# Rank sums of the first routing half move to another PSUM bank, and the tensor engine's routing tail is reordered

A Trainium2 kernel in raw Bass, reviewed for correctness before it was run.

## The reference

~~~python
import math
import jax, jax.numpy as jnp
from jax import lax
import numpy as np
D_MODEL = 1024
BATCH = 1
SEQ = 1024
DEPTH = 1
CHUNK = 64
Q_BLOCK = 128
EPS = 1e-6
N_HEADS = 8
QK_NOPE = 64
QK_ROPE = 32
QK_HEAD = QK_NOPE + QK_ROPE
V_HEAD = 64
Q_LORA = 256
KV_LORA = 128
ROPE_THETA = 10000.0
ATTN_WIDTH = N_HEADS * V_HEAD
SSM_WIDTH = 256
SSM_GROUP = 16
SSM_GROUPS = SSM_WIDTH // SSM_GROUP
SSM_STATE = 64
DT_MIN = 1e-3
DT_MAX = 1e-1
CONV_WIDTH = 256
CONV_K = 31
MIX_WIDTH = ATTN_WIDTH + SSM_WIDTH + CONV_WIDTH
IN_SIZES = [Q_LORA, KV_LORA, QK_ROPE, SSM_WIDTH, CONV_WIDTH, CONV_WIDTH]
IN_PROJ = sum(IN_SIZES)
IN_SPLITS = [int(v) for v in np.cumsum(IN_SIZES)[:-1]]
N_EGROUPS = 4
EXP_PER_GROUP = 8
N_EXPERTS = N_EGROUPS * EXP_PER_GROUP
TOP_K = 2
D_FF_E = 512
MOE_BLOCK = 128
kernel_name = "hybrid_mla_s5_conformer_hmoe"
def rms_norm(x, w, eps=EPS):
    xf = x.astype(jnp.float32)
    y = xf * lax.rsqrt(jnp.mean(xf * xf, -1, keepdims=True) + eps)
    return (y * w.astype(jnp.float32)).astype(x.dtype)
def layer_norm(x, w, b, eps=1e-5):
    xf = x.astype(jnp.float32)
    mu = jnp.mean(xf, -1, keepdims=True)
    var = jnp.mean(jnp.square(xf - mu), -1, keepdims=True)
    y = (xf - mu) * lax.rsqrt(var + eps) * w.astype(jnp.float32) + b.astype(jnp.float32)
    return y.astype(x.dtype)
def rotary(x, cos, sin):
    x1, x2 = jnp.split(x, 2, axis=-1)
    return jnp.concatenate([x1 * cos - x2 * sin, x1 * sin + x2 * cos], axis=-1)
def mla_mixer(c_q, c_kv, k_pe, cos, sin, q_a_norm, w_uq, kv_a_norm, w_ukv, q_norm, k_norm):
    B, L, _ = c_q.shape
    q = (rms_norm(c_q, q_a_norm) @ w_uq).reshape(B, L, N_HEADS, QK_HEAD)
    kv = (rms_norm(c_kv, kv_a_norm) @ w_ukv).reshape(B, L, N_HEADS, QK_NOPE + V_HEAD)
    k_nope, v = kv[..., :QK_NOPE], kv[..., QK_NOPE:]
    k = jnp.concatenate([k_nope, jnp.broadcast_to(k_pe[:, :, None, :], (B, L, N_HEADS, QK_ROPE))], -1)
    q = rms_norm(q, q_norm)
    k = rms_norm(k, k_norm)
    cos = cos.astype(q.dtype)
    sin = sin.astype(q.dtype)
    q = jnp.concatenate([q[..., :QK_NOPE], rotary(q[..., QK_NOPE:], cos, sin)], -1)
    k = jnp.concatenate([k[..., :QK_NOPE], rotary(k[..., QK_NOPE:], cos, sin)], -1)
    q = q.transpose(0, 2, 1, 3)
    k = k.transpose(0, 2, 1, 3)
    v = v.transpose(0, 2, 1, 3)
    scale = QK_HEAD ** -0.5
    chunk_id = jnp.arange(L) // CHUNK
    neg = jnp.finfo(jnp.float32).min
    outs = []
    for i in range(L // Q_BLOCK):
        q0 = i * Q_BLOCK
        kv_len = q0 + Q_BLOCK
        s = jnp.einsum('bhqd,bhkd->bhqk', q[:, :, q0:kv_len], k[:, :, :kv_len]).astype(jnp.float32) * scale
        mask = chunk_id[None, :kv_len] <= chunk_id[q0:kv_len, None]
        s = jnp.where(mask, s, neg)
        p = jax.nn.softmax(s, axis=-1).astype(v.dtype)
        outs.append(jnp.einsum('bhqk,bhkd->bqhd', p, v[:, :, :kv_len]))
    o = jnp.concatenate(outs, axis=1)
    return o.reshape(B, L, ATTN_WIDTH)
def s5_mixer(u, lam_re, lam_im, b_re, b_im, c_re, c_im, d_skip, log_dt, w_glu):
    B, L, _ = u.shape
    f32 = jnp.float32
    lam = lax.complex(lam_re.astype(f32), lam_im.astype(f32))
    dt = jnp.exp(log_dt.astype(f32))[:, None]
    lam_bar = jnp.exp(lam * dt)
    b_mat = lax.complex(b_re.astype(f32), b_im.astype(f32))
    b_bar = ((lam_bar - 1.0) / lam)[..., None] * b_mat
    c_mat = lax.complex(c_re.astype(f32), c_im.astype(f32))
    ug = u.astype(f32).reshape(B, L, SSM_GROUPS, SSM_GROUP)
    bu = jnp.einsum('blgc,gpc->blgp', ug.astype(jnp.complex64), b_bar)
    a = jnp.broadcast_to(lam_bar, bu.shape)
    def combine(e1, e2):
        a1, b1 = e1
        a2, b2 = e2
        return a1 * a2, a2 * b1 + b2
    _, xs = lax.associative_scan(combine, (a, bu), axis=1)
    y = jnp.einsum('blgp,gcp->blgc', xs, c_mat).real + d_skip.astype(f32) * ug
    y = y.reshape(B, L, SSM_WIDTH)
    z = jax.nn.gelu(y)
    out = z * jax.nn.sigmoid(z @ w_glu.astype(f32))
    return out.astype(u.dtype)
def conv_mixer(a, g, dw_w, dw_b, ln_w, ln_b):
    u = a * jax.nn.sigmoid(g)
    u = jnp.pad(u, ((0, 0), (CONV_K - 1, 0), (0, 0)))
    y = lax.conv_general_dilated(u, dw_w[:, None, :].astype(u.dtype), window_strides=(1,),
                                 padding='VALID', dimension_numbers=('NWC', 'WIO', 'NWC'),
                                 feature_group_count=CONV_WIDTH)
    y = layer_norm(y + dw_b.astype(y.dtype), ln_w, ln_b)
    return jax.nn.silu(y)
def grouped_experts(xf, expert_id, gates, w1, w3, w2):
    N, D = xf.shape
    A = N * TOP_K
    flat_e = expert_id.reshape(A)
    flat_tok = jnp.repeat(jnp.arange(N, dtype=jnp.int32), TOP_K)
    flat_gate = gates.reshape(A)
    order = jnp.argsort(flat_e)
    e_sorted = flat_e[order]
    counts = jnp.bincount(flat_e, length=N_EXPERTS)
    padded = (counts + MOE_BLOCK - 1) // MOE_BLOCK * MOE_BLOCK
    pad_end = jnp.cumsum(padded)
    pad_start = pad_end - padded
    start = jnp.cumsum(counts) - counts
    dest = pad_start[e_sorted] + jnp.arange(A, dtype=jnp.int32) - start[e_sorted]
    n_rows = (A + MOE_BLOCK - 1) // MOE_BLOCK * MOE_BLOCK + N_EXPERTS * MOE_BLOCK
    n_blocks = n_rows // MOE_BLOCK
    row_tok = jnp.full((n_rows,), N, jnp.int32).at[dest].set(flat_tok[order])
    row_gate = jnp.zeros((n_rows,), flat_gate.dtype).at[dest].set(flat_gate[order])
    block_e = jnp.minimum(jnp.searchsorted(pad_end, jnp.arange(n_blocks, dtype=pad_end.dtype) * MOE_BLOCK,
                                           side='right'), N_EXPERTS - 1)
    x_pad = jnp.concatenate([xf, jnp.zeros((1, D), xf.dtype)], axis=0)
    x_rows = x_pad[row_tok].reshape(n_blocks, MOE_BLOCK, D)
    def expert_block(args):
        xb, e = args
        hb = jax.nn.silu(xb @ w1[e]) * (xb @ w3[e])
        return hb @ w2[e]
    y_rows = lax.map(expert_block, (x_rows, block_e)).reshape(n_rows, D)
    y_rows = y_rows * row_gate[:, None].astype(y_rows.dtype)
    return jax.ops.segment_sum(y_rows, row_tok, num_segments=N + 1)[:N]
def hier_moe(h, w_grp, b_grp, w_exp, b_exp, w1, w3, w2):
    B, L, D = h.shape
    xf = h.reshape(B * L, D)
    N = xf.shape[0]
    rows = jnp.arange(N)
    grp_logits = (xf @ w_grp).astype(jnp.float32) + b_grp.astype(jnp.float32)
    p_grp = jax.nn.softmax(grp_logits, axis=-1)
    g_sel = jnp.argmax(grp_logits, axis=-1)
    exp_logits = ((xf @ w_exp).astype(jnp.float32) + b_exp.astype(jnp.float32)).reshape(N, N_EGROUPS, EXP_PER_GROUP)
    p_in = jax.nn.softmax(exp_logits[rows, g_sel], axis=-1)
    top_p, top_i = lax.top_k(p_in, TOP_K)
    top_p = top_p / jnp.sum(top_p, axis=-1, keepdims=True)
    gates = p_grp[rows, g_sel][:, None] * top_p
    expert_id = (g_sel[:, None] * EXP_PER_GROUP + top_i).astype(jnp.int32)
    y = grouped_experts(xf, expert_id, gates, w1, w3, w2)
    return y.reshape(B, L, D)
def setup_inputs(seed: int = 0) -> dict:
    key = jax.random.key(seed)
    ks = iter(jax.random.split(key, 40))
    f32 = jnp.float32
    def nrm(shape, scale):
        return jax.random.normal(next(ks), shape, f32) * scale
    def gain(shape):
        return 1.0 + 0.01 * jax.random.normal(next(ks), shape, f32)
    Lr = DEPTH
    x = jax.random.normal(next(ks), (BATCH, SEQ, D_MODEL), f32)
    offsets = jax.random.randint(next(ks), (BATCH, 1), 0, 8192, jnp.int32)
    positions = offsets + jnp.arange(SEQ, dtype=jnp.int32)[None, :]
    n_idx = jnp.arange(SSM_STATE, dtype=f32)
    lam_re = -0.5 + 0.01 * jax.random.normal(next(ks), (Lr, SSM_GROUPS, SSM_STATE), f32)
    lam_im = math.pi * n_idx + 0.01 * jax.random.normal(next(ks), (Lr, SSM_GROUPS, SSM_STATE), f32)
    log_dt = jax.random.uniform(next(ks), (Lr, SSM_GROUPS), f32, math.log(DT_MIN), math.log(DT_MAX))
    return {
        "x": x,
        "positions": positions,
        "mix_norm": gain((Lr, D_MODEL)),
        "w_in": nrm((Lr, D_MODEL, IN_PROJ), D_MODEL ** -0.5),
        "q_a_norm": gain((Lr, Q_LORA)),
        "w_uq": nrm((Lr, Q_LORA, N_HEADS * QK_HEAD), Q_LORA ** -0.5),
        "kv_a_norm": gain((Lr, KV_LORA)),
        "w_ukv": nrm((Lr, KV_LORA, N_HEADS * (QK_NOPE + V_HEAD)), KV_LORA ** -0.5),
        "q_norm": gain((Lr, QK_HEAD)),
        "k_norm": gain((Lr, QK_HEAD)),
        "ssm_lam_re": lam_re,
        "ssm_lam_im": lam_im,
        "ssm_b_re": nrm((Lr, SSM_GROUPS, SSM_STATE, SSM_GROUP), (2 * SSM_GROUP) ** -0.5),
        "ssm_b_im": nrm((Lr, SSM_GROUPS, SSM_STATE, SSM_GROUP), (2 * SSM_GROUP) ** -0.5),
        "ssm_c_re": nrm((Lr, SSM_GROUPS, SSM_GROUP, SSM_STATE), (2 * SSM_STATE) ** -0.5),
        "ssm_c_im": nrm((Lr, SSM_GROUPS, SSM_GROUP, SSM_STATE), (2 * SSM_STATE) ** -0.5),
        "ssm_d": nrm((Lr, SSM_GROUPS, SSM_GROUP), 0.5),
        "ssm_log_dt": log_dt,
        "ssm_w_glu": nrm((Lr, SSM_WIDTH, SSM_WIDTH), SSM_WIDTH ** -0.5),
        "conv_dw_w": nrm((Lr, CONV_K, CONV_WIDTH), CONV_K ** -0.5),
        "conv_dw_b": nrm((Lr, CONV_WIDTH), 0.01),
        "conv_ln_w": gain((Lr, CONV_WIDTH)),
        "conv_ln_b": nrm((Lr, CONV_WIDTH), 0.01),
        "out_norm": gain((Lr, MIX_WIDTH)),
        "w_out": nrm((Lr, MIX_WIDTH, D_MODEL), MIX_WIDTH ** -0.5),
        "ffn_norm": gain((Lr, D_MODEL)),
        "w_grp": nrm((Lr, D_MODEL, N_EGROUPS), D_MODEL ** -0.5),
        "b_grp": nrm((Lr, N_EGROUPS), 0.01),
        "w_exp": nrm((Lr, D_MODEL, N_EXPERTS), D_MODEL ** -0.5),
        "b_exp": nrm((Lr, N_EXPERTS), 0.01),
        "w1": nrm((Lr, N_EXPERTS, D_MODEL, D_FF_E), D_MODEL ** -0.5),
        "w3": nrm((Lr, N_EXPERTS, D_MODEL, D_FF_E), D_MODEL ** -0.5),
        "w2": nrm((Lr, N_EXPERTS, D_FF_E, D_MODEL), D_FF_E ** -0.5),
    }
def reference(x, positions, mix_norm, w_in, q_a_norm, w_uq, kv_a_norm, w_ukv, q_norm, k_norm,
              ssm_lam_re, ssm_lam_im, ssm_b_re, ssm_b_im, ssm_c_re, ssm_c_im, ssm_d, ssm_log_dt, ssm_w_glu,
              conv_dw_w, conv_dw_b, conv_ln_w, conv_ln_b, out_norm, w_out,
              ffn_norm, w_grp, b_grp, w_exp, b_exp, w1, w3, w2):
    inv_freq = ROPE_THETA ** (-jnp.arange(0, QK_ROPE, 2, dtype=jnp.float32) / QK_ROPE)
    ang = positions.astype(jnp.float32)[..., None] * inv_freq
    cos = jnp.cos(ang)[:, :, None, :]
    sin = jnp.sin(ang)[:, :, None, :]
    for l in range(DEPTH):
        h = rms_norm(x, mix_norm[l])
        proj = h @ w_in[l]
        c_q, c_kv, k_pe, u_ssm, conv_a, conv_g = jnp.split(proj, IN_SPLITS, axis=-1)
        y_attn = mla_mixer(c_q, c_kv, k_pe, cos, sin, q_a_norm[l], w_uq[l], kv_a_norm[l], w_ukv[l],
                           q_norm[l], k_norm[l])
        y_ssm = s5_mixer(u_ssm, ssm_lam_re[l], ssm_lam_im[l], ssm_b_re[l], ssm_b_im[l], ssm_c_re[l],
                         ssm_c_im[l], ssm_d[l], ssm_log_dt[l], ssm_w_glu[l])
        y_conv = conv_mixer(conv_a, conv_g, conv_dw_w[l], conv_dw_b[l], conv_ln_w[l], conv_ln_b[l])
        g = out_norm[l]
        y = jnp.concatenate([
            rms_norm(y_attn, g[:ATTN_WIDTH]),
            rms_norm(y_ssm, g[ATTN_WIDTH:ATTN_WIDTH + SSM_WIDTH]),
            rms_norm(y_conv, g[ATTN_WIDTH + SSM_WIDTH:]),
        ], axis=-1)
        x = x + y @ w_out[l]
        x = x + hier_moe(rms_norm(x, ffn_norm[l]), w_grp[l], b_grp[l], w_exp[l], b_exp[l],
                         w1[l], w3[l], w2[l])
    return x
_drawn_inputs = setup_inputs
def setup_inputs(seed=0):
    import zlib
    import numpy as np
    out = dict(_drawn_inputs(seed))
    spreads = {}
    factors = {'mix_norm': 3.291,
     'q_a_norm': 4.456,
     'kv_a_norm': 3.151,
     'q_norm': 4.241,
     'k_norm': 5.335,
     'ssm_lam_re': 8.0,
     'conv_dw_b': 4.287,
     'conv_ln_w': 4.404,
     'conv_ln_b': 8.0,
     'out_norm': 3.437,
     'ffn_norm': 3.24,
     'b_grp': 5.56,
     'b_exp': 4.213}
    for name, (base, spread) in spreads.items():
        noise = np.random.default_rng([zlib.crc32(name.encode()), seed]).standard_normal(out[name].shape)
        drawn = base * np.exp(spread * noise) if base else spread * noise
        out[name] = __import__('jax').numpy.asarray(drawn.astype(out[name].dtype))
    for name, factor in factors.items():
        out[name] = (out[name] * factor).astype(out[name].dtype)
    return out
~~~

## The kernel before

This version passed the check below.

Parts that the change does not touch are left out, as marked.

~~~python
from contextlib import ExitStack
import numpy as np
import concourse.bass as bass
from concourse import mybir
ALU = mybir.AluOpType
ACT = mybir.ActivationFunctionType
F32 = mybir.dt.float32
F32R = mybir.dt.float32r
I32 = mybir.dt.int32
U32 = mybir.dt.uint32
AX = mybir.AxisListType.X
P = 128
EPS = 1e-6
LN_EPS = 1e-5
LINKS = 13
PI = float(np.pi)
TWO_PI_SAFE = 6.2831850
TWO_PI_HI = 6.28125
TWO_PI_LO = 2.0 * PI - TWO_PI_HI
ROUND = 1.5 * 2.0 ** 23
ROUND16 = 1.5 * 2.0 ** 7
NEG = -3.0e38
SKIP_ROW = float(1 << 20)
def build(nc, x, positions, mix_norm, w_in, q_a_norm, w_uq, kv_a_norm, w_ukv, q_norm, k_norm,
          lam_re, lam_im, b_re, b_im, c_re, c_im, d_skip, log_dt, w_glu,
          dw_w, dw_b, ln_w, ln_b, out_norm, w_out,
          ffn_norm, w_grp, b_grp, w_exp, b_exp, w1, w3, w2, out):
    T, D = x.shape[1], x.shape[2]
    NT, KC = T // P, D // P
    QL, KL = q_a_norm.shape[1], kv_a_norm.shape[1]
    QH = q_norm.shape[1]
    H = w_uq.shape[2] // QH
    RD, ND = QH - QH // 3 * 2, QH // 3 * 2
    HR = RD // 2
    VD = w_ukv.shape[2] // H - ND
    G, S = lam_re.shape[1], lam_re.shape[2]
    C = b_re.shape[3]
    SW, CW, TAPS = G * C, dw_w.shape[2], dw_w.shape[1]
    NPAIR = G // 2
    STEP = P // C
    NJ = T // STEP
    EG, NE = w_grp.shape[2], w_exp.shape[2]
    EPG = NE // EG
    FF = w1.shape[3]
    FC = FF // P
    OVF = 2 * T // P
    NBLK = NE + OVF
    FIRST_OV = 2
    NS = NE + FIRST_OV
    ROUTE = ((0, NT // 2), (NT // 2, NT))
    RANK_BANK = (4, 2)
    assert (T, D, NT, KC, QH, RD, ND, VD) == (1024, 1024, 8, 8, 96, 32, 64, 64)
    assert STEP == NT and NJ == P and SW == CW == 256 and S == 64 and 2 * C == 32
    CQ0, CKV0, KPE0, U0, A0, G0 = 0, QL, QL + KL, QL + KL + RD, QL + KL + RD + SW, QL + KL + RD + SW + CW
    NIN = G0 + CW
    SCALE = float(QH) ** -0.5
    AW = H * VD
    with ExitStack() as ctx:
        def sb(name, shape, dt=F32):
            return ctx.enter_context(nc.sbuf_tensor(name, shape, dt))[tuple(slice(0, n) for n in shape)]
        def sem(name):
            return ctx.enter_context(nc.semaphore(name))
        WORDS = 50300
        OHT0 = 48960
        base = -(-nc.sbuf_base // 32) * 32
        arena = sb("arena", [P, WORDS])
        assert nc.sbuf_base == base + 4 * WORDS
        def at(off, *dims, parts=P):
            n = int(np.prod(dims))
            assert off + n <= WORDS
            v = arena[0:parts, off:off + n]
            if len(dims) == 2:
                return v.rearrange("p (a b) -> p a b", b=dims[1])
            if len(dims) == 3:
                return v.rearrange("p (a b c) -> p a b c", b=dims[1], c=dims[2])
            if len(dims) == 4:
                return v.rearrange("p (a b c d) -> p a b c d", b=dims[1], c=dims[2], d=dims[3])
            return v
        def own(name, off, a, b, dt):
            t_ = nc.alloc_sbuf_tensor_at(name, [P, a * b], dt, offset=base + 4 * off)
            return t_[:, :].rearrange("p (a b) -> p a b", b=b)
        hT = at(0, KC, NT, P)
        win = at(8192, KC, NIN)
        PADW = T + TAPS - 1
        upad = at(17664, 2, PADW)
        cqT = at(19772, 2, T)
        ckvT = at(21820, T)
        kpe = at(22844, NT, RD)
        S0, YT0 = 23104, 44096
        xin = [at((S0, S0 + 2048, S0 + 4096, YT0 + 2048)[k], 2, D) for k in range(4)]
        wuq = at(S0 + 2048, 2, H * QH)
        wglu = at(S0 + 3584, 2, SW)
        utok = at(S0 + 4096, G, STEP, C)
        U = at(S0 + 6144, G, NJ)
        toep = at(S0 + 8192, G, P)
        WT = at(S0 + 10240, 2, NPAIR, P)
        CL = at(S0 + 12288, 2, NPAIR, STEP + 1, C)
        W = at(S0 + 14592, 2, NPAIR, STEP, C)
        cosj = at(S0 + 16640, NPAIR, NJ)
        sinj = at(S0 + 17664, NPAIR, NJ)
        decay = at(S0 + 18688, NPAIR, NJ)
        Bz = at(S0 + 19712, 2, NPAIR, 2, C)
        CTt = at(S0 + 20224, 2, NPAIR, C)
        C2 = at(S0 + 20480, 2, P)
        Bb = at(S0 + 20736, 2, NPAIR, C)
        Hk = at(YT0, NPAIR, STEP, C, parts=2 * C)
        Braw = at(YT0 + 1024, 2, NPAIR, C)
        kst = at(YT0 + 1280, NT, RD)
        sigT = at(19772, 2, T)
        sqc = [at(49216, T), at(S0 + 19712, T), at(16384, T)]
        cacc = at(YT0 + 2048, 2, T)
        wukv = at(48192, H * (ND + VD))
        tmp = at(49216, 1024)
        Vrot = at(S0 + 4096, 2, NPAIR, NJ)
        Zs = at(S0 + 10240, 2, NPAIR, NJ)
        Xp = at(S0 + 4096, 2, NPAIR, NJ)
        yssm = at(S0 + 16736, NT, SW)
        zT = at(S0 + 6144, 2, T)
        sout = at(S0 + 12640, NT, SW)
        y_squares = at(S0 + 18784, NT, SW)
        cperm = at(S0 + 14592, 2, NT, P)
        ctok = at(S0 + 14688, NT, CW)
        yTr = own("yT_raw", YT0, 4, NT * P, F32)
        yT = yTr.rearrange("p c (i j) -> p c i j", j=P)
        qraw = at(0, NT, H * QH)
        kraw = at(6144, NT, H * ND)
        vtok = at(10240, NT, H * VD)
        qn = [at(14336 + 768 * b, NT, QH) for b in range(2)]
        kn = [at(14336 + 1536, NT, QH), at(48192, NT, QH)]
        sqq = [at(14336 + 1280 * b, H, QH) for b in range(2)]
        sqk = [at(14336 + 1280 * b + 768, H, ND) for b in range(2)]
        rot = at(14336 + 2304, 2, NT, RD)
        rot_dve = at(14336 + 2816, 2, NT, RD)
        qT = [at(S0 + 1024 * b, T) for b in range(2)]
# ... lines 135 to 138 left out
        OC = AW // P
# ... lines 140 to 149 left out
        EW = KC * FF
# ... lines 151 to 223 left out
        psum = ctx.enter_context(nc.psum_tensor("psum", [P, 8, 512], F32))
        kpe_d = nc.dram_tensor("kpe_scratch", [T, RD], F32).ap()
        h2_d = nc.dram_tensor("h2_scratch", [T, D], F32).ap()
        orms_d = nc.dram_tensor("orms_scratch", [T, 1], F32).ap()
# ... lines 228 to 249 left out
        oT_high, y_out_filled, y_out_saved = sems("oT_high y_out_filled y_out_saved")
        fnorm_in, ranks_saved, wr_scaled, x2T_filled, x2T_saved = sems("fnorm_in ranks_saved wr_scaled x2T_filled x2T_saved")
        q_turned, k_turned, qT_saved, kT_saved = sems("q_turned k_turned qT_saved kT_saved")
        s_filled, s_masked, s_max, p_ready, pT_filled = sems("s_filled s_masked s_max p_ready pT_filled")
# ... lines 254 to 274 left out
        X_IN = (x01_in, x23_in, x45_in, x67_in)
        W13_IN, W2_IN = ((w1_a_in, w3_a_in), (w1_b_in, w3_b_in)), (w2_a_in, w2_b_in)
        FILLED = (a_filled, b_filled)
        ROWS_IN, Y_OUT = (rows_a_in, rows_b_in), (y_a_out, y_b_out)
        H2_OUT = (h2_a_stored, h2_b_stored)
        F_XT = lambda i, k: 2 * i + k + 4 * (2 * i // NT)
        F_AG = lambda half, m: (NT + 4) * half + NT + m
        F_U = lambda i: 2 * NT + 8 + i
        F_LAT = lambda half, m: 3 * NT + 8 + 2 * m + half
        F_SSQ = 3 * NT + 14
        F_QKV = lambda i, k: F_SSQ + 1 + 4 * i + k
        R_P1, R_P2, R_C, R_W, R_H, R_U, R_V, R_CONV, R_Y, R_GLU = range(10)
        F_Z = lambda c, b: F_QKV(NT - 1, 3) + 1 + 2 * c + b
        STEPS = H * NT
        ORDER = [i for k in range(NT // 4) for i in (NT - 1 - 2 * k, NT - 2 - 2 * k, 2 * k + 1, 2 * k)]
        tile_of = [ORDER[n % NT] for n in range(STEPS)]
        PAIRS = STEPS // 2
        fills_of = [i // 4 + 1 for i in tile_of]
        first_fill = [sum(fills_of[:n]) for n in range(STEPS + 1)]
        FILLS = first_fill[STEPS]
# ... lines 295 to 298 left out
        Y_PIECE_AT = {STEPS - 2 * NT + n: k for k, n in enumerate((1, 2, 4, 6, 8, 10, 11, 12))}
        HEAD_BANK = 7
        Y_SUM_AT = {NT - 1: 0, NT + 1: 1, 3 * NT + 1: 2, 3 * NT + 3: 3}
        Y_TURN_AT = {NT * (3 + k // 4) + 6 + k % 4: k for k in range(NT)}
        def next_part(n):
            return (n // NT + 1, n % NT - 2) if n // NT + 1 < H and 2 <= n % NT <= 5 else None
        PIECES = len(Y_PIECE_AT)
# ... lines 306 to 644 left out
        def _(act):
# ... lines 646 to 758 left out
            SQUARED_BEHIND = {1: (0,), 2: (1,), 4: (2,), 5: (3,), 6: (4, 5), 7: (6, 7)}
# ... lines 760 to 813 left out
            def exponentials(n):
# ... lines 815 to 818 left out
                L = (i + 1) * P
# ... lines 820 to 854 left out
            def gate_exponentials(part):
                i0, i1 = ROUTE[part]
                act.wait_ge(expg_in, part + 1)
                act.activation(expg[:, i0:i1], expg[:, i0:i1], ACT.Exp).then_inc(expg_done, 1)
                act.wait_ge(expe_in, part + 1)
                act.activation(expe[:, i0:i1], expe[:, i0:i1], ACT.Exp).then_inc(expe_done, 1)
            for i in range(NT):
# ... lines 862 to 867 left out
                act.activation(x2T.rearrange("p (k c) n -> p k (c n)", k=2), psum[:, 4:6, :], ACT.Copy).then_inc(x2T_saved, 1)
                if i == ROUTE[0][1]:
                    gate_exponentials(0)
            gate_exponentials(1)
# ... lines 872 to 960 left out
        def _(dve):
# ... lines 962 to 974 left out
            M_, A_, S_ = ALU.mult, ALU.add, ALU.subtract
# ... lines 976 to 1302 left out
                if n % 2 == 1:
                    save_ohT(n // 2)
                if n - 1 in Y_PIECE_AT:
                    rest_y_piece(Y_PIECE_AT[n - 1])
            save_o(PAIRS - 1)
            def out_bank(i):
                return psum[:, 2 * (i % 2):2 * (i % 2) + 2, :]
            dve.wait_ge(x_again, 16)
            for i in range(NT):
                if i == NT - 2:
                    dve.wait_ge(x_again, 32)
                dve.wait_ge(y_out_filled, i + 1)
                xi = x2[:, i, :].rearrange("p (a n) -> p a n", a=2)
                dve.tensor_tensor(xi, xi, out_bank(i), A_).then_inc(y_out_saved, 1)
                dve.wait_ge(oT_high, i + 1)
                for c in range(OC):
                    part = oTh[:, c].rearrange("p (i j) -> p j i", i=NT)[:, 16 * i:16 * i + 16, :]
                    last = dve.tensor_tensor(oTl[:, c].rearrange("p (i j) -> p j i", i=NT)[:, 16 * i:16 * i + 16, :],
                                             psum[:, 4 + i % 4, c * P:(c + 1) * P].rearrange("p (j i) -> p j i", i=NT),
                                             part.bitcast(F32), S_)
                last.then_inc(oT_saved, 1)
                if i < OC:
                    dve.wait_ge(wo_high, i + 1)
                    dve.scalar_tensor_tensor(wOl[:, i, :], wOr[:, i, :], normc[:, KC + i:KC + i + 1],
                                             wOh[:, i, :].bitcast(F32), M_, S_).then_inc(wo_split, 1)
            dve.wait_ge(scratch_in, 32)
            dve.wait_ge(fnorm_in, 16)
            def save_logits(i):
                dve.wait_ge(lg_filled, i + 1)
                dve.wait_ge(x2_rms, i + 1)
                dve.scalar_tensor_tensor(lg[:, i, :], psum[:, 6 + i % 2, 0:EG + NE], st[:, 104 + i:105 + i], brow[:, :],
                                         M_, A_).then_inc(lg_saved, 1)
            def choose(part):
                i0, i1 = ROUTE[part]
                n_t = i1 - i0
                gl, el = lg[:, i0:i1, 0:EG], lg[:, i0:i1, EG:EG + NE].rearrange("p t (g k) -> p t g k", g=EG)
                og, eg, gmx, t_, a1, a2 = (v_[:, i0:i1] for v_ in (ohg, expg, gm, rt, m1, m2))
                e1, e2, h1, h2_, dif, sl = (v_[:, i0:i1] for v_ in (es, es2, oh[0], oh[1], expe, sel))
                def over(a, n_):
                    return a.unsqueeze(2).to_broadcast([P, n_t, n_])
                def first_max(hot, top, x_, n_):
                    link(dve.reduce_max(top, x_, AX))
                    tt(hot, x_, over(top, n_), ALU.is_equal)
                    tt(hot, hot, wrank[:, 8 - n_:8].unsqueeze(1).to_broadcast([P, n_t, n_]), M_)
                    link(dve.reduce_max(t_, hot, AX))
                    tt(hot, hot, over(t_, n_), ALU.is_equal)
                dve.wait_ge(lg_saved, i1)
                first_max(og, gmx, gl, EG)
                tt(eg, gl, over(gmx, EG), S_)
                dve.sem_inc(expg_in, 1)
                tt(sl, el, og.unsqueeze(3).to_broadcast([P, n_t, EG, EPG]), M_)
                link(dve.reduce_sum(e1, sl.rearrange("p t g k -> p t k g"), AX))
                first_max(h1, a1, e1, EPG)
                flat2 = "p t k -> p (t k)"
                stt(e2.rearrange(flat2), h1.rearrange(flat2), -1e30, e1.rearrange(flat2), M_, A_)
                first_max(h2_, a2, e2, EPG)
                tt(dif, a2, a1, S_)
                dve.sem_inc(expe_in, 1)
                for k in range(2):
                    tt(pick[k][:, i0:i1].rearrange("p t (g k) -> p t g k", g=EG), og.unsqueeze(3).to_broadcast([P, n_t, EG, EPG]),
                       (h1, h2_)[k].unsqueeze(2).to_broadcast([P, n_t, EG, EPG]), M_)
                tt(both[:, i0:i1], pick[0][:, i0:i1], pick[1][:, i0:i1], A_)
                dve.sem_inc(picks_ready, 1)
                if part == 0:
                    link(dve.memset(prior[:, 0, :], 0.0))
                for i in range(i0, i1):
                    tt(prior[:, i + 1, :], prior[:, i, :], both[:, i, :], A_)
                dve.sem_inc(picks_ready, 1)
                dve.wait_ge(expg_done, part + 1)
                link(dve.reduce_sum(t_, eg, AX))
                dve.wait_ge(expe_done, part + 1)
                ts(a1, dif, 1.0, None, A_)
                tt(t_, t_, a1, M_)
                link(dve.reciprocal(gate[:, 0, i0:i1], t_))
                tt(gate[:, 1, i0:i1], gate[:, 0, i0:i1], dif, M_)
            def place(part):
                i0, i1 = ROUTE[part]
                n_t = i1 - i0
                every = [P, 2, n_t, NE]
                pk, wk = picks[:, :, i0:i1], work[:, :, i0:i1]
                order, bk, rw, f0 = (v_[:, :, i0:i1] for v_ in (order_, nth, row, first))
                vt, vg = val[:, 0, :, i0:i1], val[:, 1, :, i0:i1]
                dve.wait_ge(ranks_filled, part + 1)
                tt(wk, pk, psum[:, RANK_BANK[part], 0:n_t * NE].rearrange("p (t e) -> p t e", e=NE).unsqueeze(1).to_broadcast(every), M_)
                dve.sem_inc(ranks_saved, 1)
                link(dve.reduce_sum(order, wk, AX))
                ts(bk, order, 63.5, 1.0 / P, S_, M_)
                ts(bk, bk, ROUND, None, A_)
                ts(bk, bk, ROUND, None, S_)
                stt(rw, bk, -float(P), order, M_, A_)
                ts(f0, bk, 0.0, None, ALU.is_equal)
                tt(vt, f0, tokf[:, i0:i1].unsqueeze(1).to_broadcast([P, 2, n_t]), M_)
                tt(vg, f0, gate[:, :, i0:i1], M_)
                for n in range(2):
                    tt(blkval[:, :, i0:i1, n, :], pk, val[:, n, :, i0:i1].unsqueeze(3).to_broadcast(every), M_)
                for k in range(2):
                    tt(rowhot[:, k, i0:i1, :], iota_j[:, :].unsqueeze(1).to_broadcast([P, n_t, P]),
                       rw[:, k].unsqueeze(2).to_broadcast([P, n_t, P]), ALU.is_equal)
                    dve.sem_inc(slots_ready, 1)
            def save_table(c0, c1, bank):
                v_ = psum[:, bank, 0:2 * (c1 - c0)].rearrange("p (v b) -> p v b", v=2)
                half = P // 2
                ts(tabi[:, c0:c1:2, 0], v_[:, 0, 0::2], SKIP_ROW, None, A_)
                if c0 == 0:
                    dve.sem_inc(tab_ready, 1)
                for to, src in ((slice(0, half), slice(half, P)), (slice(half, P), slice(0, half))):
                    ts(tabi[to, c0 + 1:c1:2, 0], v_[src, 0, 1::2], SKIP_ROW, None, A_)
                    link(dve.tensor_copy(tabf[to, c0 + 1:c1:2, 1], v_[src, 1, 1::2]))
                link(dve.tensor_copy(tabf[:, c0:c1:2, 1], v_[:, 1, 0::2]))
            ts(tokf[:, :], toki[:, :], -SKIP_ROW, None, A_)
            def rest_w13(k, b, e, halves=(0, 1)):
                for h in halves:
                    c = slice(h * KC // 2, (h + 1) * KC // 2)
                    dve.wait_ge(W13H_READY[k], 2 * e + (h + 1))
                    dve.tensor_tensor(w13l[b][k][:, c, :], w13[b][k][:, c, :], w13h[k][:, c, :].bitcast(F32),
                                      S_).then_inc(W13_SPLIT[k], 1)
            def normalize(i):
                dve.wait_ge(x2_rms, i + 1)
                if i >= 2:
                    dve.wait_ge(H2_OUT[i % 2], 16 * (i // 2))
                qc = "p (q c) -> p q c"
                dve.scalar_tensor_tensor(h2[i % 2].rearrange("p (c q) -> p q c", c=KC), x2[:, i, :].rearrange(qc, c=KC),
                                         st[:, 104 + i:105 + i], fnorm.rearrange(qc, c=KC), M_, M_).then_inc(h2_ready, 1)
            for i in range(NT):
                dve.wait_ge(out_filled, i + 1)
                xi = x2[:, i, :].rearrange("p (a n) -> p a n", a=2)
                if i == 0:
                    dve.wait_ge(y_out_saved, NT)
                dve.scalar_tensor_tensor(xi, out_bank(i), st[:, 120 + i:121 + i], xi, M_, A_).then_inc(x2_ready, 1)
                if i >= 1:
                    normalize(i - 1)
                    save_logits(i - 1)
                if i == ROUTE[0][1]:
                    choose(0)
                if i == ROUTE[0][1] + 1:
                    place(0)
            normalize(NT - 1)
            save_logits(NT - 1)
            choose(1)
            place(1)
            ts(nov, psum[:, 3, 0:NE], 63.5, 1.0 / P, A_, M_)
            ts(nov, nov, ROUND, None, A_)
            ts(nov, nov, ROUND + 1.0, 0.0, S_, ALU.max)
            dve.wait_ge(tab_filled, 2)
            save_table(0, NE, 1)
            dve.sem_inc(tab_ready, 1)
            def rest_heT(e):
                dve.wait_ge(heTh_saved, e + 1)
                dve.tensor_tensor(heTl.rearrange("p c n -> p (c n)"), psum[:, 2, :],
                                  heTh.rearrange("p c n -> p (c n)").bitcast(F32), S_).then_inc(heT_saved, 1)
            def rest_xgT(e):
                dve.wait_ge(xgTh_saved, e + 1)
                dve.tensor_tensor(xgTl.rearrange("p c n -> p (c n)"), psum[:, 3:5, :].rearrange("p k n -> p (k n)"),
                                  xgTh.rearrange("p c n -> p (c n)").bitcast(F32), S_).then_inc(xgT_saved, 1)
            def rest_w2(b, e):
                for h in range(2):
                    c = slice(h * FC // 2, (h + 1) * FC // 2)
                    dve.wait_ge(w2h_ready, 2 * e + (h + 1))
                    dve.tensor_tensor(w2l[b][:, c, :], w2s[b][:, c, :], w2h[:, c, :].bitcast(F32), S_).then_inc(w2_split, 1)
            def hidden(e):
                dve.wait_ge(silu_e, e + 1)
                dve.wait_ge(b_filled, e + 1)
                qc = "p (q c) -> p q c"
                dve.tensor_tensor(he.rearrange("p (c q) -> p q c", c=FC), sil.rearrange(qc, c=FC), psum[:, 1, :].rearrange(qc, c=FC),
                                  M_).then_inc(he_ready, 1)
            def save_y(b, e):
                dve.wait_ge(idxs_copied, e + 1)
# ... lines 1470 to 1547 left out
        def _(pe):
# ... lines 1549 to 1555 left out
            pe.wait_ge(consts_made, 1)
            def keep_busy(bank, n):
                for _ in range(n):
                    pe.transpose(bank[:, 0:P], ident[:, :], ident[:, :])
# ... lines 1560 to 1696 left out
            for c in range(2):
# ... lines 1698 to 1703 left out
                if c == 0:
                    keep_busy(lo(F_Z(1, 1)), 26)
            def turn_y(k):
                src, second = (ctok, sout)[k // 4], k // 4
# ... lines 1708 to 1732 left out
                if part == 0 and h - 1 in (4, 5):
                    pe.wait_ge(y_saved, 4 * (h - 4))
                bank = HEAD_BANK if h else part
                for i in range(4 * k, 4 * k + 4):
                    last = pe.transpose(psum[0:QH, bank, (i % 4) * P:(i % 4 + 1) * P], buf[:, i, :], ident[:, :])
                last.then_inc(turned, 1)
            def scores(n):
                h, i = n // NT, tile_of[n]
                if n % NT == 0:
                    pe.wait_ge(qT_saved, 2 * h + 2)
                    pe.wait_ge(kT_saved, 2 * h + 2)
                if n >= 2:
                    pe.wait_ge(p_ready, n - 1)
                L = (i + 1) * P
                for k in range((L + 511) // 512):
                    w = min(512, L - 512 * k)
                    last = pe.matmul(psum[:, 2 * (n % 2) + k, 0:w], qT[h % 2][0:QH, i * P:(i + 1) * P], kT[h % 2][0:QH, 512 * k:512 * k + w],
                                     start=True, stop=True)
                last.then_inc(s_filled, 1)
            def saved(f):
                pe.wait_ge(pT_saved_a, saved_a[f + 1])
                if saved_v[f + 1]:
                    pe.wait_ge(pT_saved_v, saved_v[f + 1])
            def turn_probs(n):
                pe.wait_ge(p_ready, n + 1)
                for f in range(first_fill[n], first_fill[n + 1]):
                    if f >= 2:
                        saved(f - 2)
                    j0 = 4 * (f - first_fill[n])
                    for j in range(j0, min(j0 + 4, tile_of[n] + 1)):
                        last = pe.transpose(psum[:, 4 + f % 2, (j - j0) * P:(j - j0 + 1) * P], prob[n % 2][:, j * P:(j + 1) * P], ident[:, :])
                    last.then_inc(pT_filled, 1)
            def values(m):
                if m >= 1:
                    pe.wait_ge(o_saved, 2 * m)
                h, tiles = 2 * m // NT, tile_of[2 * m:2 * m + 2]
                saved(first_fill[2 * m + 2] - 1)
                for j in range(tiles[0] + 1):
                    for k in range(2):
                        if j <= tiles[k]:
                            last = pe.matmul(psum[k * VD:(k + 1) * VD, 6, 0:P], vtok[:, j, h * VD:(h + 1) * VD],
                                             probT[(first_fill[2 * m + k] + j // 4) % 4][:, j % 4, :],
                                             start=(j == 0), stop=(j == tiles[k]))
                last.then_inc(pv_done, 1)
            def turn_values(m):
                pe.wait_ge(ohT_saved, m + 1)
                pe.transpose(psum[:, 6, P:2 * P], ohT[m % 2], ident[:, :]).then_inc(otok_filled, 1)
            hi(R_GLU)
            pe.wait_ge(lo_drained, F_Z(1, 1) + 1)
            for i in range(NT):
                if i == NT - 2:
                    for part in range(4):
                        turn_head(0, part)
                for c in range(2):
                    last = pe.matmul(psum[:, 4 + i // 2, (i % 2) * 256:(i % 2 + 1) * 256], zT[:, c, i * P:(i + 1) * P], wglu[:, c, :],
                                     start=(c == 0), stop=(c == 1))
            last.then_inc(hi_filled, 1)
            scores(0)
            scores(1)
            pe.wait_ge(hi_drained, R_GLU + 1)
            keep_busy(psum[:, HEAD_BANK, :], 10)
            for n in range(STEPS):
                turn_probs(n)
                if n % 2 == 0 and n >= 2:
                    turn_values(n // 2 - 1)
                if n + 2 < STEPS:
                    scores(n + 2)
                if next_part(n):
                    turn_head(*next_part(n))
                if n in Y_TURN_AT:
                    turn_y(Y_TURN_AT[n])
                if n % 2 == 1:
                    values(n // 2)
            def turn_o(i):
                if i >= 4:
                    pe.wait_ge(oT_saved, i - 3)
                for c in range(OC):
                    last = pe.transpose(psum[:, 4 + i % 4, c * P:(c + 1) * P], otok[:, i, c * P:(c + 1) * P], ident[:, :])
                last.then_inc(oT_filled, 1)
            def turn_x2(i):
                pe.wait_ge(x2_ready, i + 1)
                if i >= 1:
                    pe.wait_ge(x2T_saved, i)
                if i == ROUTE[0][1] + 1:
                    pe.wait_ge(ranks_saved, 1)
                for c in range(KC):
                    last = pe.transpose(psum[:, 4 + c // 4, (c % 4) * P:(c % 4 + 1) * P], x2[:, i, c * P:(c + 1) * P], ident[:, :])
                last.then_inc(x2T_filled, 1)
            def project_out(i, x_parts, w_parts, done):
                parts = ((x_parts[0], w_parts[0]), (x_parts[1], w_parts[0]), (x_parts[0], w_parts[1]))
                for k in range(2):
                    for c in range(OC):
                        for n, (x_, w_) in enumerate(parts):
                            last = pe.matmul(psum[:, 2 * (i % 2) + k, :], x_[:, c, i * P:(i + 1) * P], w_[:, c, 512 * k:512 * (k + 1)],
                                             start=(c == 0 and n == 0), stop=(c == OC - 1 and n == 2))
                    if k == 0 and done is out_filled and i >= 1:
                        turn_x2(i - 1)
                last.then_inc(done, 1)
            pe.wait_ge(y_part_split, PIECES)
            for i in range(NT):
                if i >= 2:
                    pe.wait_ge(y_out_saved, i - 1)
                project_out(i, (yTh, yTl), (wYh, wYl), y_out_filled)
                if i == 0:
                    turn_values(PAIRS - 1)
                    pe.wait_ge(o_saved, H * NT)
                turn_o(i)
            pe.wait_ge(oT_saved, 5)
            keep_busy(psum[:, 4, :], 12)
            pe.wait_ge(oT_saved, NT)
            pe.wait_ge(wo_split, OC)
            def logits(i):
                pe.wait_ge(x2T_saved, i + 1)
                if i == 0:
                    pe.wait_ge(wr_scaled, 1)
                if i >= 2:
                    pe.wait_ge(lg_saved, i - 1)
                for c in range(KC):
                    last = pe.matmul(psum[:, 6 + i % 2, 0:EG + NE], x2T[:, c, :], wr[:, c, :], start=(c == 0), stop=(c == KC - 1))
                last.then_inc(lg_filled, 1)
            def ranks(part):
                i0, i1 = ROUTE[part]
                pe.wait_ge(picks_ready, 2 * part + 1)
                o = psum[:, RANK_BANK[part], 0:(i1 - i0) * NE]
                pe.matmul(o, before[:, :], both[:, i0:i1].rearrange("p t e -> p (t e)"), start=True, stop=False)
                pe.wait_ge(picks_ready, 2 * part + 2)
                last = pe.matmul(o, ones[:, :], prior[:, i0:i1].rearrange("p t e -> p (t e)"), start=False, stop=True)
                if part == 1:
                    last = pe.matmul(psum[:, 3, 0:NE], ones[:, :], prior[:, NT, :], start=True, stop=True)
                last.then_inc(ranks_filled, 1)
            def table(part):
                i0, i1 = ROUTE[part]
                for k in range(2):
                    pe.wait_ge(slots_ready, 2 * part + k + 1)
                    for i in range(i0, i1):
                        last = pe.matmul(psum[:, 1, 0:2 * NE], rowhot[:, k, i, :], blkval[:, k, i].rearrange("p v e -> p (v e)"),
                                         start=(i == 0 and k == 0), stop=(i == NT - 1 and k == 1))
                last.then_inc(tab_filled, 1)
            def overflow_table():
                pe.wait_ge(ov_slots, 1)
                for i in range(NT):
                    for k in range(2):
                        last = pe.matmul(psum[:, 7, 0:2 * OVF], rowhot[:, k, i, :], ovval[:, k, i].rearrange("p v o -> p (v o)"),
                                         start=(i == 0 and k == 0), stop=(i == NT - 1 and k == 1))
                last.then_inc(ov_filled, 1)
            for i in range(NT):
                if i < 2:
                    pe.wait_ge(y_out_saved, NT - 1 + i)
                else:
                    pe.wait_ge(x2_ready, i - 1)
                project_out(i, (oTh, oTl), (wOh, wOl), out_filled)
                if i >= 1:
                    logits(i - 1)
                if i == ROUTE[0][1] + 1:
                    ranks(0)
            turn_x2(NT - 1)
            keep_busy(psum[:, 0, :], 6)
            logits(NT - 1)
            table(0)
            keep_busy(psum[:, 0, :], 28)
            ranks(1)
            keep_busy(psum[:, 0, :], 28)
            table(1)
            keep_busy(psum[:, 0, :], 36)
            def turn_rows(b, e, gathers):
                pe.wait_ge(ROWS_IN[b], gathers)
                for c in range(KC):
                    last = pe.transpose(psum[:, 3 + c // 4, (c % 4) * P:(c % 4 + 1) * P], xg[b][:, c * P:(c + 1) * P], ident[:, :])
                last.then_inc(xgT_filled, 1)
            def up(k, b, e):
                parts = ((xgTh, w13h[k]), (xgTl, w13h[k]), (xgTh, w13l[b][k]))
                for c in range(KC):
                    if c % (KC // 2) == 0:
                        pe.wait_ge(W13_SPLIT[k], 2 * e + (1 + 2 * c // KC))
                    for n, (x_, w_) in enumerate(parts):
                        last = pe.matmul(psum[:, k, :], x_[:, c, :], w_[:, c, :], start=(c == 0 and n == 0), stop=(c == KC - 1 and n == 2))
                last.then_inc(FILLED[k], 1)
            def turn_hidden(e):
                pe.wait_ge(he_ready, e + 1)
                for c in range(FC):
                    last = pe.transpose(psum[:, 2, c * P:(c + 1) * P], he[:, c * P:(c + 1) * P], ident[:, :])
                last.then_inc(heT_filled, 1)
            def down(b, e, turn_last=False):
                pe.wait_ge(heT_saved, e + 1)
                pe.wait_ge(w2_split, 2 * e + 2)
                pe.wait_ge(y_saved_a, e + 1)
                pe.wait_ge(y_saved_v, e + 1)
                parts = ((heTh, w2h), (heTl, w2h), (heTh, w2l[b]))
                for k in range(2):
                    for c in range(FC):
                        for n, (h_, w_) in enumerate(parts):
                            last = pe.matmul(psum[:, 5 + k, :], h_[:, c, :], w_[:, c, 512 * k:512 * (k + 1)],
                                             start=(c == 0 and n == 0), stop=(c == FC - 1 and n == 2))
                    if turn_last and k == 0:
                        turn_hidden(e + 1)
                last.then_inc(y_filled, 1)
            pe.wait_ge(tab_ready, 2)
            turn_rows(0, 0, 16)
            keep_busy(psum[:, 0, :], 14)
            pe.wait_ge(xgT_saved, 1)
            up(0, 0, 0)
            up(1, 0, 0)
            turn_rows(1, 1, 16)
            overflow_table()
            keep_busy(psum[:, 2, :], 10)
            with pe.Fori(0, NS // 2 - 1) as it:
                for b in (1, 0):
                    e = 2 * it + (2 - b)
                    pe.wait_ge(xgT_saved, e + 1)
                    pe.wait_ge(silu_e, e)
                    up(0, b, e)
                    turn_hidden(e - 1)
                    up(1, b, e)
                    turn_rows(1 - b, e + 1, 16 * it + 32)
                    down(1 - b, e - 1)
            pe.wait_ge(xgT_saved, NS)
            pe.wait_ge(silu_e, NS - 1)
            up(0, 1, NS - 1)
            turn_hidden(NS - 2)
            up(1, 1, NS - 1)
            down(0, NS - 2, turn_last=True)
            pe.wait_ge(heT_saved, NS)
            pe.wait_ge(w2_split, 2 * NS)
            parts = ((heTh_last, w2h_last), (heTl_last, w2h_last), (heTh_last, w2l[1]))
            for k in range(2):
                for c in range(FC):
                    for n, (h_, w_) in enumerate(parts):
                        last = pe.matmul(psum[:, k, :], h_[:, c, :], w_[:, c, 512 * k:512 * (k + 1)],
                                         start=(c == 0 and n == 0), stop=(c == FC - 1 and n == 2))
            last.then_inc(y_filled, 1)
            def ov_products(b, it):
                e = 2 * it + (NS + b)
                turn_rows(b, e, 16 * it + 16 * (NS // 2 + 1))
                pe.wait_ge(xgT_saved, e + 1)
                up(0, b, e)
                up(1, b, e)
                turn_hidden(e)
                down(b, e)
            pe.wait_ge(ov_table, 1)
            n_ov = pe.value_load(ovi[0:1, OVF + 1:OVF + 2], min_val=0, max_val=OVF)
            with pe.If(n_ov > FIRST_OV):
                with pe.Fori(0, OVF // 2 - 1) as it:
                    ov_products(0, it)
                    ov_products(1, it)
_INS = ["x", "positions", "mix_norm", "w_in", "q_a_norm", "w_uq", "kv_a_norm", "w_ukv", "q_norm", "k_norm",
# ... lines 1978 to 1980 left out
def kernel(**inputs):
# ... lines 1982 to 1987 left out
    for name in _INS:
        a = _np.ascontiguousarray(inputs[name])
        arrays[f"in_{name}"] = a
        args.append(nc.dram_tensor(f"in_{name}", a.shape, _mybir.dt.from_np(a.dtype), kind="ExternalInput").ap())
    x = arrays["in_x"]
    out = nc.dram_tensor("out_0", x.shape, _mybir.dt.float32, kind="ExternalOutput").ap()
# ... lines 1994 to 1997 left out
~~~

## The change

The expert-rank sums of the first routing half leave bank 4, which the `x2` transposes need, and go to columns 256 to 383 of bank 6, beside the 36 logit columns. `turn_x2` then no longer has to wait for `ranks_saved`, so the tensor engine need not stall in the middle of `project_out`. At the end, `ranks(1)` is issued ahead of `table(0)`, so the vector engine can start placing the second half while the first half's table is built. The filler transposes between the two tables are shortened.

~~~diff
--- before.py
+++ after.py
@@ -47,9 +47,9 @@
     NBLK = NE + OVF
     FIRST_OV = 2
     NS = NE + FIRST_OV
     ROUTE = ((0, NT // 2), (NT // 2, NT))
-    RANK_BANK = (4, 2)
+    RANKS_AT = ((6, 256), (2, 0))
     assert (T, D, NT, KC, QH, RD, ND, VD) == (1024, 1024, 8, 8, 96, 32, 64, 64)
     assert STEP == NT and NJ == P and SW == CW == 256 and S == 64 and 2 * C == 32
     CQ0, CKV0, KPE0, U0, A0, G0 = 0, QL, QL + KL, QL + KL + RD, QL + KL + RD + SW, QL + KL + RD + SW + CW
     NIN = G0 + CW
@@ -1382,9 +1382,9 @@
                 pk, wk = picks[:, :, i0:i1], work[:, :, i0:i1]
                 order, bk, rw, f0 = (v_[:, :, i0:i1] for v_ in (order_, nth, row, first))
                 vt, vg = val[:, 0, :, i0:i1], val[:, 1, :, i0:i1]
                 dve.wait_ge(ranks_filled, part + 1)
-                tt(wk, pk, psum[:, RANK_BANK[part], 0:n_t * NE].rearrange("p (t e) -> p t e", e=NE).unsqueeze(1).to_broadcast(every), M_)
+                tt(wk, pk, psum[:, RANKS_AT[part][0], RANKS_AT[part][1]:RANKS_AT[part][1] + n_t * NE].rearrange("p (t e) -> p t e", e=NE).unsqueeze(1).to_broadcast(every), M_)
                 dve.sem_inc(ranks_saved, 1)
                 link(dve.reduce_sum(order, wk, AX))
                 ts(bk, order, 63.5, 1.0 / P, S_, M_)
                 ts(bk, bk, ROUND, None, A_)
@@ -1812,10 +1812,8 @@
             def turn_x2(i):
                 pe.wait_ge(x2_ready, i + 1)
                 if i >= 1:
                     pe.wait_ge(x2T_saved, i)
-                if i == ROUTE[0][1] + 1:
-                    pe.wait_ge(ranks_saved, 1)
                 for c in range(KC):
                     last = pe.transpose(psum[:, 4 + c // 4, (c % 4) * P:(c % 4 + 1) * P], x2[:, i, c * P:(c + 1) * P], ident[:, :])
                 last.then_inc(x2T_filled, 1)
             def project_out(i, x_parts, w_parts, done):
@@ -1852,9 +1850,9 @@
                 last.then_inc(lg_filled, 1)
             def ranks(part):
                 i0, i1 = ROUTE[part]
                 pe.wait_ge(picks_ready, 2 * part + 1)
-                o = psum[:, RANK_BANK[part], 0:(i1 - i0) * NE]
+                o = psum[:, RANKS_AT[part][0], RANKS_AT[part][1]:RANKS_AT[part][1] + (i1 - i0) * NE]
                 pe.matmul(o, before[:, :], both[:, i0:i1].rearrange("p t e -> p (t e)"), start=True, stop=False)
                 pe.wait_ge(picks_ready, 2 * part + 2)
                 last = pe.matmul(o, ones[:, :], prior[:, i0:i1].rearrange("p t e -> p (t e)"), start=False, stop=True)
                 if part == 1:
@@ -1887,12 +1885,12 @@
                     ranks(0)
             turn_x2(NT - 1)
             keep_busy(psum[:, 0, :], 6)
             logits(NT - 1)
-            table(0)
             keep_busy(psum[:, 0, :], 28)
             ranks(1)
-            keep_busy(psum[:, 0, :], 28)
+            table(0)
+            keep_busy(psum[:, 0, :], 12)
             table(1)
             keep_busy(psum[:, 0, :], 36)
             def turn_rows(b, e, gathers):
                 pe.wait_ge(ROWS_IN[b], gathers)
~~~

## The check

The check is the build for the chip, then a run in the instruction-level simulator with its race detector on. The run must end, and the outputs must be finite and agree with the reference within bounds. The ways it can end:

A. it passes
B. a data race: two accesses to the same memory (SBUF, PSUM or DRAM) that nothing orders, a PSUM bank conflict among them
C. a semaphore race: a wait that different increments can meet, or an increment or clear that is not ordered with a wait and can change what the wait sees
D. deadlock or hang: instructions wait on each other for ever, whether the build finds the cycle, the simulator stops, or the run times out
E. NaN or inf turns up in an output or on the way
F. wrong values: finite, but they differ from the reference by more than the check allows
G. a read of memory that was never written or still holds another tile's data, or an access out of bounds
H. the build refuses the kernel: no space, an operand or instruction that the hardware rules do not allow, or a check of the builder such as low-precision accumulation
I. the chip stops the program with an error

## The review, before the run

**Bank 6, the new home of `ranks(0)`.** With NT = 8, `ROUTE[0][1]` is 4, so `ranks(0)` runs at trip i = 5, directly behind `logits(4)`. `logits(4)` writes `psum[:, 6 + i % 2, 0:EG + NE]`, which is bank 6, columns 0:36. `ranks(0)` then writes bank 6, columns 256:384, on the same 128 partitions.

The vector engine reads the logits in `save_logits(4)`, at its own trip i = 5. That read waits for `lg_filled` 5 and `x2_rms` 5.

`ranks(0)` waits only for `picks_ready` 1 and 2. Both increments come from `choose(0)`, at vector trip 4, after `save_logits(3)` and before `save_logits(4)`. So the rank matmuls may run before, during or after the read of bank 6. `place(0)` waits for `ranks_filled` after `save_logits(4)`, which orders only the later read.

No bytes overlap, but the Trainium skill's PSUM page says that a TensorE write and a VectorE read in one bank and quadrant collide even at disjoint columns, and that software must order them by bank.

By rough timing, after the second `picks_ready` the vector engine still has five small operations, the 1024-wide `x2` update and `normalize(4)` to run. The rank matmuls would then usually finish first. That is timing, not an edge.

The rest of the kernel orders by bank. `values(m)` writes bank 6 columns 0:P and waits for `o_saved`, the drain of columns P:2P, although `ohT_saved` already frees its own columns. The old `ranks(0)` wrote bank 4 only after `logits(4)` had waited for `x2T_saved` 5, and `turn_x2(5)` waited for `ranks_saved`.

**Later users of bank 6.** `logits(5)` uses bank 7. `logits(6)` follows `turn_x2(6)`, which waits for `x2_ready` 7. The vector engine raises that at trip 6, after `place(0)`. This is ordered.

**Removing the `ranks_saved` wait.** `turn_x2(5)` writes banks 4 and 5, where no rank sums remain, and `x2T_saved` still guards them. The semaphore is still incremented, with no visible wait left; that is harmless.

**Accumulation.** The two matmuls of `ranks(0)` have nothing between them on the tensor queue. `start=True` clears bank 6's written bits only after `logits(4)` has closed its group. `logits(6)` opens with its own `start=True` and does not erase rank data. Values are safe.

**Tail order.** `ranks(1)` needs `picks_ready` 3 and 4 from `choose(1)`, which does not depend on `table(0)`. `table(0)` needs `slots_ready` 1 and 2 from `place(0)`. No cycle appears. `tab_filled` still reaches 2 only after `table(1)`.

Bank 1 holds the open table group across `keep_busy(psum[:, 0, :], 12)`, which touches bank 0 only. Banks 2 and 3 for `ranks(1)` were drained before `x2_ready` 8, which `turn_x2(7)` waits for.

**New overlap.** `place(1)` can now run beside `table(0)`. It writes `rowhot` and `blkval` for tiles 4:8 while `table(0)` reads tiles 0:4; these are disjoint by index. `work` would matter only if it shared space with `rowhot` or `blkval`, and those layout lines are not shown. This is a smaller doubt.

**Shapes and initialisation.** Columns 256:384 hold 4 × 32 = 128 values and fit the 512-column bank. All 128 partitions are written before the read. The vector operation still has one PSUM input.

**Least trusted place:** `ranks(0)` in bank 6 against `save_logits(4)`. One wait in `ranks(0)` for `lg_saved` 5 would close it.

Chances: A 0.30, B 0.62, C 0.01, D 0.02, E 0.01, F 0.02, G 0.01, H 0.005, I 0.005.

Forecast: B.

## The result

The version failed with a data race.

~~~text
PsumBankConflict: PSUM bank conflict (core 0): DVE READ(psum) and the earlier PE WRITE(psum) both use PSUM bank 6, partitions 0-31, and nothing orders them: the earlier instruction is PE instruction #1856 and engine DVE is only synchronized with PE instructions through #1854. Two engines may not access one 2048-byte PSUM bank within the same 32-partition quadrant at the same time, reads included and whether or not their bytes overlap (here partitions 0-127 on PE and 0-127 on DVE): the bank is one single-ported RAM per partition and the hardware does not arbitrate. On trn2 the NEFF runs to completion and NRT reports TRAINIUM_NC_ERROR_TYPE_PSUM_COLLISION (NRT_EXEC_COMPLETED_WITH_ERR, code 1004), a colliding read can return corrupted data and a colliding Activation or DVE write is mostly dropped; measured for every pairing of a PE write, an Activation read or write and a DVE read or write in one block, clean across quadrants and across banks. Order the two with a semaphore wait, or put them on different banks. (neuron-cc's scheduler fences such pairs, in a pass concourse does not run; Tile serializes the accesses to each PSUM bank.)
Prior Instruction I-6748 :  PE Matmult wait:S[picks_ready]>=2 out=[dt.float32@psum_set+3328:[[4096, 128], [1, 128]]] in=[dt.float32@arena_set+44672:[[50300, 128], [1, 128]], dt.float32@ones_set:[[128, 128], [1, 128]]] start_tensor_calc=False stop_tensor_calc=True tile_size=(128, 128) tile_position=(0, 0)  update:S[ranks_filled]++1
Current Instruction I-3780 : DVE TensorScalarPtr wait:S[x2_rms]>=5 out=[dt.float32@rope_set+144:[[512, 128], [1, 36]]] in=[dt.float32@psum_set+3072:[[4096, 128], [1, 36]], dt.float32@st_set+108:[[128, 128], [1, 1]], dt.float32@brow_set:[[36, 128], [1, 36]]] op0=AluOpType.mult reverse0=False op1=AluOpType.add reverse1=False apply_transpose=False is_tensor_scalar_addr=False is_scalar_tensor_tensor=True is_tensor_tensor_scan=False negate_second_output=False  update:S[lg_saved]++1
~~~

## The repair

A later version passed the same check. Against the failing version:

~~~diff
--- before.py
+++ after.py
@@ -42,19 +42,19 @@
     EG, NE = w_grp.shape[2], w_exp.shape[2]
     EPG = NE // EG
     FF = w1.shape[3]
     FC = FF // P
     OVF = 2 * T // P
     NBLK = NE + OVF
     FIRST_OV = 2
     NS = NE + FIRST_OV
     ROUTE = ((0, NT // 2), (NT // 2, NT))
-    RANKS_AT = ((6, 256), (2, 0))
+    RANK_BANK = (7, 2)
     assert (T, D, NT, KC, QH, RD, ND, VD) == (1024, 1024, 8, 8, 96, 32, 64, 64)
     assert STEP == NT and NJ == P and SW == CW == 256 and S == 64 and 2 * C == 32
     CQ0, CKV0, KPE0, U0, A0, G0 = 0, QL, QL + KL, QL + KL + RD, QL + KL + RD + SW, QL + KL + RD + SW + CW
     NIN = G0 + CW
     SCALE = float(QH) ** -0.5
     AW = H * VD
     with ExitStack() as ctx:
         def sb(name, shape, dt=F32):
             return ctx.enter_context(nc.sbuf_tensor(name, shape, dt))[tuple(slice(0, n) for n in shape)]
@@ -1324,19 +1324,19 @@
                 if i < OC:
                     dve.wait_ge(wo_high, i + 1)
                     dve.scalar_tensor_tensor(wOl[:, i, :], wOr[:, i, :], normc[:, KC + i:KC + i + 1],
                                              wOh[:, i, :].bitcast(F32), M_, S_).then_inc(wo_split, 1)
             dve.wait_ge(scratch_in, 32)
             dve.wait_ge(fnorm_in, 16)
             def save_logits(i):
                 dve.wait_ge(lg_filled, i + 1)
                 dve.wait_ge(x2_rms, i + 1)
-                dve.scalar_tensor_tensor(lg[:, i, :], psum[:, 6 + i % 2, 0:EG + NE], st[:, 104 + i:105 + i], brow[:, :],
+                dve.scalar_tensor_tensor(lg[:, i, :], psum[:, 6, 0:EG + NE], st[:, 104 + i:105 + i], brow[:, :],
                                          M_, A_).then_inc(lg_saved, 1)
             def choose(part):
                 i0, i1 = ROUTE[part]
                 n_t = i1 - i0
                 gl, el = lg[:, i0:i1, 0:EG], lg[:, i0:i1, EG:EG + NE].rearrange("p t (g k) -> p t g k", g=EG)
                 og, eg, gmx, t_, a1, a2 = (v_[:, i0:i1] for v_ in (ohg, expg, gm, rt, m1, m2))
                 e1, e2, h1, h2_, dif, sl = (v_[:, i0:i1] for v_ in (es, es2, oh[0], oh[1], expe, sel))
                 def over(a, n_):
                     return a.unsqueeze(2).to_broadcast([P, n_t, n_])
@@ -1377,19 +1377,19 @@
                 tt(gate[:, 1, i0:i1], gate[:, 0, i0:i1], dif, M_)
             def place(part):
                 i0, i1 = ROUTE[part]
                 n_t = i1 - i0
                 every = [P, 2, n_t, NE]
                 pk, wk = picks[:, :, i0:i1], work[:, :, i0:i1]
                 order, bk, rw, f0 = (v_[:, :, i0:i1] for v_ in (order_, nth, row, first))
                 vt, vg = val[:, 0, :, i0:i1], val[:, 1, :, i0:i1]
                 dve.wait_ge(ranks_filled, part + 1)
-                tt(wk, pk, psum[:, RANKS_AT[part][0], RANKS_AT[part][1]:RANKS_AT[part][1] + n_t * NE].rearrange("p (t e) -> p t e", e=NE).unsqueeze(1).to_broadcast(every), M_)
+                tt(wk, pk, psum[:, RANK_BANK[part], 0:n_t * NE].rearrange("p (t e) -> p t e", e=NE).unsqueeze(1).to_broadcast(every), M_)
                 dve.sem_inc(ranks_saved, 1)
                 link(dve.reduce_sum(order, wk, AX))
                 ts(bk, order, 63.5, 1.0 / P, S_, M_)
                 ts(bk, bk, ROUND, None, A_)
                 ts(bk, bk, ROUND, None, S_)
                 stt(rw, bk, -float(P), order, M_, A_)
                 ts(f0, bk, 0.0, None, ALU.is_equal)
                 tt(vt, f0, tokf[:, i0:i1].unsqueeze(1).to_broadcast([P, 2, n_t]), M_)
                 tt(vg, f0, gate[:, :, i0:i1], M_)
@@ -1837,27 +1837,27 @@
                 turn_o(i)
             pe.wait_ge(oT_saved, 5)
             keep_busy(psum[:, 4, :], 12)
             pe.wait_ge(oT_saved, NT)
             pe.wait_ge(wo_split, OC)
             def logits(i):
                 pe.wait_ge(x2T_saved, i + 1)
                 if i == 0:
                     pe.wait_ge(wr_scaled, 1)
-                if i >= 2:
-                    pe.wait_ge(lg_saved, i - 1)
+                if i >= 1:
+                    pe.wait_ge(lg_saved, i)
                 for c in range(KC):
-                    last = pe.matmul(psum[:, 6 + i % 2, 0:EG + NE], x2T[:, c, :], wr[:, c, :], start=(c == 0), stop=(c == KC - 1))
+                    last = pe.matmul(psum[:, 6, 0:EG + NE], x2T[:, c, :], wr[:, c, :], start=(c == 0), stop=(c == KC - 1))
                 last.then_inc(lg_filled, 1)
             def ranks(part):
                 i0, i1 = ROUTE[part]
                 pe.wait_ge(picks_ready, 2 * part + 1)
-                o = psum[:, RANKS_AT[part][0], RANKS_AT[part][1]:RANKS_AT[part][1] + (i1 - i0) * NE]
+                o = psum[:, RANK_BANK[part], 0:(i1 - i0) * NE]
                 pe.matmul(o, before[:, :], both[:, i0:i1].rearrange("p t e -> p (t e)"), start=True, stop=False)
                 pe.wait_ge(picks_ready, 2 * part + 2)
                 last = pe.matmul(o, ones[:, :], prior[:, i0:i1].rearrange("p t e -> p (t e)"), start=False, stop=True)
                 if part == 1:
                     last = pe.matmul(psum[:, 3, 0:NE], ones[:, :], prior[:, NT, :], start=True, stop=True)
                 last.then_inc(ranks_filled, 1)
             def table(part):
                 i0, i1 = ROUTE[part]
                 for k in range(2):
~~~

## Which parts matter

Each of these was run through the same check:

- only the part of the repair at lines 1333 to 1333 (from `dve.scalar_tensor_tensor(lg[:, i, :], psum[:, 6 + i % 2, 0:EG + NE], s`) of the failing version: failed with a data race ("PsumBankConflict: PSUM bank conflict (core 0): PE WRITE(psum) and the earlier DVE READ(psum) both use PSUM bank 6, partitions 0-31, and nothing orders them: the earlier instruction is DVE instruction #723 and engine PE is only synchronized with DVE instructions through #721. Two engines may not access one 2048-byte PSUM bank within the same 32-partition quadrant at the same time, reads included and whether or not their bytes overlap (here partitions 0-127 on DVE and 0-127 on PE): the bank is one single-ported RAM per partition and the hardware does not a")
- only the part of the repair at lines 1846 to 1849 (from `if i >= 2:`) of the failing version: failed with a data race, as before
- the repair without its part at lines 1333 to 1333 (from `dve.scalar_tensor_tensor(lg[:, i, :], psum[:, 6 + i % 2, 0:EG + NE], s`) of the failing version: gave wrong values ("output 0 (1, 1024, 1024): relative error 6.176e-01 (under 2e-2 is asked for); farthest at (0, 977, 533): 1.7450754642486572 for -32.402679443359375")
- the repair without its part at lines 1846 to 1849 (from `if i >= 2:`) of the failing version: failed with a data race ("PsumBankConflict: PSUM bank conflict (core 0): PE WRITE(psum) and the earlier DVE READ(psum) both use PSUM bank 6, partitions 0-31, and nothing orders them: the earlier instruction is DVE instruction #723 and engine PE is only synchronized with DVE instructions through #721. Two engines may not access one 2048-byte PSUM bank within the same 32-partition quadrant at the same time, reads included and whether or not their bytes overlap (here partitions 0-127 on DVE and 0-127 on PE): the bank is one single-ported RAM per partition and the hardware does not a")

## Why

**The fault.** Two lines touch bank 6 with nothing between them. The tensor engine writes it through `RANKS_AT = ((6, 256), (2, 0))`, in the two matmuls of `ranks(0)`. The vector engine reads it in `save_logits(4)`, through `psum[:, 6 + i % 2, 0:EG + NE]`.

**Matching the message.** The prior instruction writes `psum_set+3328`, which is 6·512 + 256, with `ones` and `wait:S[picks_ready]>=2`. That is the second matmul of `ranks(0)`. The current instruction reads `psum_set+3072`, which is 6·512, 36 columns wide, with `wait:S[x2_rms]>=5` and scalar column 108 = 104 + 4. That is `save_logits(4)`.

**Order of events.**
1. On the tensor engine, trip i = 5 runs `project_out(5)`, `logits(4)` and then `ranks(0)`. `logits(4)` raises `lg_filled` to 5 on its last matmul, and the two rank matmuls follow directly.
2. `save_logits(4)` waits for `lg_filled` 5. That synchronises it through the last matmul of `logits(4)` and no further. This fits the message: synchronised through #1854, conflict with #1856, the second of the two that follow.
3. In the other direction, `ranks(0)` waits only for `picks_ready` 1 and 2. `choose(0)` raises both at vector trip 4, before the vector engine reaches `save_logits(4)` at trip 5.

The first logical reader, `place(0)`, does wait for `ranks_filled`. The logit read ahead of it does not. The disjoint columns 0:36 and 256:384 do not help, because the hazard is per bank and quadrant. The old bank 4 was free of this: `logits(4)` had waited for `x2T_saved` 5, and `turn_x2(5)` waited for `ranks_saved`.

**What the repair does.** It has three linked pieces.
- `RANK_BANK = (7, 2)` with its two uses removes the reported pair: `ranks(0)` leaves the bank that `save_logits(4)` reads.
- `logits` writes every tile to bank 6, so `logits(5)` no longer writes bank 7 over rank sums that `place(0)` may not have read. Sharing one bank needs the tighter wait, `lg_saved` ≥ i instead of i − 1, so that `save_logits(i - 1)` is done before `logits(i)`.
- `save_logits` reads bank 6 for every tile, to follow the writer.

**What the part runs show.** With only the `logits` part, the race stays as before, since the ranks still sit in bank 6. In the two runs where `save_logits` reads bank 6 but `logits` still alternates, a different conflict appears. The numbers fit `save_logits(1)` (#723) against `logits(2)`. Vector trip 2 issues the `x2` update, `normalize(1)` and `save_logits(1)`. `turn_x2(2)` orders the tensor engine behind the update (#721) only, and `lg_saved` 1 covers only tile 0. With everything but the `save_logits` part, odd tiles are read from bank 7, where no logits are written any more, and the values are wrong.

So, alongside the bank move, neither of these parts works without the other. This is a cure: the ranks now share no bank with a concurrent reader, and the new sharing has its own wait. Moving the ranks to bank 7 alone was not run. By reading, `logits(5)` could then overwrite them before `place(0)`.

**Unconnected.** The dropped `ranks_saved` wait, the order of `ranks(1)` and `table(0)`, and the filler counts all stay in the repaired version.

**Smaller alternative, not run.** Keep bank 6 and add `pe.wait_ge(lg_saved, 5)` in `ranks(0)`. No cycle shows in the printed lines, since the tensor work that `save_logits(4)` needs is issued earlier.

## On a chip

Harm is possible whenever the two accesses overlap in time: the Trainium skill's PSUM page reports that a TensorE write against a VectorE read in one bank and quadrant raises `PSUM_COLLISION` (status 1004) even at disjoint columns, and that the colliding read mostly returns wrong data. Here that read supplies tile 4's routing logits. Whether the overlap would occur in a given run on a chip is not shown.

## The review in hindsight

The forecast was right, and so was the place. The deciding step was to compare where `picks_ready` is raised (in `choose(0)`, vector trip 4) with where the vector engine next reads bank 6 (`save_logits(4)`, trip 5), and to note that `place(0)`'s wait on `ranks_filled` "orders only the later read". Its guess that the rank matmuls would usually finish first agrees with the message, which lists the tensor write as the earlier access.

Two small flaws remain. Having found no edge between the accesses and cited the rule that makes that a conflict, it still gave passing 0.30; the only support for that was timing, which it had itself dismissed as "not an edge". Also, its precedent that `o_saved` is "the drain of columns P:2P" rests on the name and on `turn_values`, because the body of `save_o` is not printed. The verdict did not depend on it.

## What to carry to other kernels

When a result moves to a free range of columns in a PSUM bank, list every access to that whole bank by every engine, and for each pair on different engines find the wait that puts one access after the other. A wait at the result's own reader does not order an unrelated read of the same bank that comes before it in that engine's queue. When two alternating buffers become one, writer, reader and wait must change together: the wait has to cover the previous trip instead of the one before it.
